# Start of the attention phase: inverse RMS read straight from PSUM, stack and ones initialisation moved to GpSimd, forget-gate steps respread over iteration 0

A Trainium2 kernel in raw Bass, reviewed for correctness before it was run.

## The reference

~~~python
import math
import jax, jax.numpy as jnp
from jax import lax
import numpy as np
D_MODEL = 1024
BATCH = 1
SEQ = 1024
DEPTH = 2
N_MIXERS = 2
N_CONV = (DEPTH + 1) // 2
N_ATTN = DEPTH // 2
CONV_WIDTH = 3
HEAD_DIM = 64
N_HEADS = D_MODEL // HEAD_DIM
Q_BLOCK = 128
RMS_EPS = 1e-6
kernel_name = "hybrid_shortconv_forgetting_attention"
def _rmsnorm(x, g):
    xf = x.astype(jnp.float32)
    inv = lax.rsqrt(jnp.mean(xf * xf, axis=-1, keepdims=True) + RMS_EPS)
    return (xf * inv * g.astype(jnp.float32)).astype(x.dtype)
def _short_conv_layer(x, norm_g, w_in, conv_w, w_out):
    h = _rmsnorm(x, norm_g)
    proj = jnp.einsum('bsd,de->bse', h, w_in)
    b_g, c_g, xin, z = jnp.split(proj, 4, axis=-1)
    u = c_g * xin
    y = lax.conv_general_dilated(
        u, conv_w[:, None, :].astype(u.dtype),
        window_strides=(1,), padding=[(CONV_WIDTH - 1, 0)],
        dimension_numbers=('NWC', 'WIO', 'NWC'),
        feature_group_count=D_MODEL)
    y = b_g * y * jax.nn.silu(z)
    return x + jnp.einsum('bse,ed->bsd', y, w_out)
def _forgetting_attention(q, k, v, log_f):
    S = q.shape[2]
    c = jnp.cumsum(log_f, axis=-1)
    scale = 1.0 / math.sqrt(HEAD_DIM)
    kpos = jnp.arange(S)
    neg = jnp.finfo(jnp.float32).min
    def block(i):
        start = i * Q_BLOCK
        qb = lax.dynamic_slice_in_dim(q, start, Q_BLOCK, axis=2)
        cb = lax.dynamic_slice_in_dim(c, start, Q_BLOCK, axis=2)
        s = jnp.einsum('bhqd,bhkd->bhqk', qb, k) * scale
        s = s + cb[..., :, None] - c[..., None, :]
        qpos = start + jnp.arange(Q_BLOCK)
        s = jnp.where(kpos[None, :] <= qpos[:, None], s, neg)
        p = jax.nn.softmax(s, axis=-1)
        return jnp.einsum('bhqk,bhkd->bhqd', p, v)
    out = lax.map(block, jnp.arange(S // Q_BLOCK))
    nb, b, h, qn, dh = out.shape
    return jnp.transpose(out, (1, 2, 0, 3, 4)).reshape(b, h, nb * qn, dh)
def _attn_layer(x, norm_g, w_in, b_f, q_g, k_g, w_out):
    B, S, D = x.shape
    h = _rmsnorm(x, norm_g)
    proj = jnp.einsum('bsd,de->bse', h, w_in)
    q = proj[..., 0 * D:1 * D]
    k = proj[..., 1 * D:2 * D]
    v = proj[..., 2 * D:3 * D]
    z = proj[..., 3 * D:4 * D]
    f_logit = proj[..., 4 * D:].astype(jnp.float32) + b_f.astype(jnp.float32)
    to_heads = lambda t: jnp.transpose(t.reshape(B, S, N_HEADS, HEAD_DIM), (0, 2, 1, 3))
    q = _rmsnorm(to_heads(q), q_g).astype(jnp.float32)
    k = _rmsnorm(to_heads(k), k_g).astype(jnp.float32)
    v = to_heads(v).astype(jnp.float32)
    log_f = jnp.transpose(jax.nn.log_sigmoid(f_logit), (0, 2, 1))
    o = _forgetting_attention(q, k, v, log_f)
    o = jnp.transpose(o, (0, 2, 1, 3)).reshape(B, S, D).astype(x.dtype)
    o = o * jax.nn.silu(z)
    return x + jnp.einsum('bse,ed->bsd', o, w_out)
def setup_inputs(seed: int = 0) -> dict:
    key = jax.random.key(seed)
    ks = jax.random.split(key, 12)
    D = D_MODEL
    s_d = D ** -0.5
    x = jax.random.normal(ks[0], (BATCH, SEQ, D), jnp.float32)
    conv_norm_g = 1.0 + 0.02 * jax.random.normal(ks[1], (N_CONV, D), jnp.float32)
    conv_w_in = jax.random.normal(ks[2], (N_CONV, D, 4 * D), jnp.float32) * s_d
    conv_w = jax.random.normal(ks[3], (N_CONV, CONV_WIDTH, D), jnp.float32) * (CONV_WIDTH ** -0.5)
    conv_w_out = jax.random.normal(ks[4], (N_CONV, D, D), jnp.float32) * s_d
    attn_norm_g = 1.0 + 0.02 * jax.random.normal(ks[5], (N_ATTN, D), jnp.float32)
    attn_w_in = jax.random.normal(ks[6], (N_ATTN, D, 4 * D + N_HEADS), jnp.float32) * s_d
    attn_b_f = jax.random.uniform(ks[7], (N_ATTN, N_HEADS), jnp.float32, 1.0, 4.0)
    attn_q_norm_g = 1.0 + 0.02 * jax.random.normal(ks[8], (N_ATTN, HEAD_DIM), jnp.float32)
    attn_k_norm_g = 1.0 + 0.02 * jax.random.normal(ks[9], (N_ATTN, HEAD_DIM), jnp.float32)
    attn_w_out = jax.random.normal(ks[10], (N_ATTN, D, D), jnp.float32) * s_d
    return {"x": x, "conv_norm_g": conv_norm_g, "conv_w_in": conv_w_in, "conv_w": conv_w,
            "conv_w_out": conv_w_out, "attn_norm_g": attn_norm_g, "attn_w_in": attn_w_in,
            "attn_b_f": attn_b_f, "attn_q_norm_g": attn_q_norm_g, "attn_k_norm_g": attn_k_norm_g,
            "attn_w_out": attn_w_out}
def reference(x, conv_norm_g, conv_w_in, conv_w, conv_w_out, attn_norm_g, attn_w_in,
              attn_b_f, attn_q_norm_g, attn_k_norm_g, attn_w_out):
    for i in range(DEPTH):
        j = i // N_MIXERS
        if i % N_MIXERS == 0:
            x = _short_conv_layer(x, conv_norm_g[j], conv_w_in[j], conv_w[j], conv_w_out[j])
        else:
            x = _attn_layer(x, attn_norm_g[j], attn_w_in[j], attn_b_f[j],
                            attn_q_norm_g[j], attn_k_norm_g[j], attn_w_out[j])
    return x
_drawn_inputs = setup_inputs
def setup_inputs(seed=0):
    import zlib
    import numpy as np
    out = dict(_drawn_inputs(seed))
    spreads = {}
    factors = {'attn_norm_g': 7.692, 'attn_q_norm_g': 8.0, 'attn_k_norm_g': 8.0}
    for name, (base, spread) in spreads.items():
        noise = np.random.default_rng([zlib.crc32(name.encode()), seed]).standard_normal(out[name].shape)
        drawn = base * np.exp(spread * noise) if base else spread * noise
        out[name] = __import__('jax').numpy.asarray(drawn.astype(out[name].dtype))
    for name, factor in factors.items():
        out[name] = (out[name] * factor).astype(out[name].dtype)
    return out
~~~

## The kernel before

This version passed the check below.

Parts that the change does not touch are left out, as marked.

~~~python
import concourse.bass as bass
from concourse import mybir
from contextlib import ExitStack
F32 = mybir.dt.float32
F32R = mybir.dt.float32r
BF16 = mybir.dt.bfloat16
ALU = mybir.AluOpType
ACT = mybir.ActivationFunctionType
AX = mybir.AxisListType
P = 128
D = 1024
S = 1024
KT = D // P
KH = KT // 2
NH = 16
DH = D // NH
PAIRS = NH // 2
HALF = S // 2
TAPS = 3
EPS = 1e-6
MASKED = -3.0e38
N_FORGET, N_AIN, N_AOUT = 0, 1, 4 * KT + 1
N_TILES = 5 * KT + 1
CONV_COLUMNS = [1, 2, 3, 0]
ATTN_COLUMNS = [0, 1, 3, 2]
B_PROJ, B_SCORE, B_PT, B_OUT, B_MISC = 0, 2, 4, 6, 7
PRODUCTS = 7
Q, G, E, F = 0, 1, 2, 3
BANK = (Q, G, E, Q, F, E, F)
OPENS = (True, True, True, False, True, False, False)
PER_STEP = 2 * PRODUCTS
CONV_STEPS = KT
RING = 5
ORDER = [0, 4, 1, 5, 2, 6, 3, 7]
BANKS = (0, 4, 1, 5, 2, 6, 3, 7)
B12_SLOT = 6
Y_SLOT = 3
STEPS = [(x, t) for x in range(2) for t in (3, 2, 1, 0)]
CHUNK0 = [0, 4, 7, 9, 10, 14, 17, 19]
CHUNKS = 20
# ... lines 41 to 44 left out
AHEAD = 4
def counted(value):
    return not isinstance(value, int) or value > 0
ENTRIES0 = 8
# ... lines 49 to 53 left out
ENTRIES = out_entry(KT, 0)
def group(sp, e):
    return 2 * (sp - 1) + e + 1
def hybrid(nc, x, w_cin, w_cout, w_ain, w_forget, w_aout, conv_gain, conv_taps, attn_gain, b_forget,
           q_gain, k_gain, out):
    x1_dram = nc.dram_tensor("x1_dram", [P, KT, S], F32, kind="Internal").ap()
    c_dram = nc.dram_tensor("c_dram", [NH, 4, S], F32, kind="Internal").ap()
    with ExitStack() as ctx:
        def sb(name, shape, dt=F32, where=ctx):
            return where.enter_context(nc.sbuf_tensor(name, shape, dt))
        def sem(name):
            return ctx.enter_context(nc.semaphore(name))
        ps = ctx.enter_context(nc.psum_tensor("ps", [P, 8, HALF], F32))
# ... lines 67 to 133 left out
        sq_raw = sb("sq_raw", [P, HALF], where=sq_ctx)
        sq_ctx.close()
        sq_lo = sb("sq_lo", [P, HALF], F32R)
        newton = sb("newton", [P, HALF])
        pt_lo = sb("pt_lo", [P, 2, HALF], F32R)
        forget_ctx = ExitStack()
        wf = sb("wf", [P, KT, 3 * NH], F32R, where=forget_ctx)
        wf_raw = sb("wf_raw", [P, KT, NH], where=forget_ctx)
        forget_ctx.close()
        w_raw = sb("w_raw", [P, 2, KT, P])
        w_hi0 = sb("w_hi0", [P, KT, P], F32R)
        w_lo0 = sb("w_lo0", [P, KT, P], F32R)
        osum = sb("osum", [P, HALF])
        sq_hi = sb("sq_hi", [P, HALF], F32R)
        y0 = sb("y0", [P, HALF])
        p_small = sb("p_small", [P, 2, 3 * P * 2])
        h_lo1 = sb("h_lo1", [P, KH, S], F32R)
        sb("ubuf_end", [P, 8])
        mbuf = sq2
        w_hi, w_lo = (w_hi0, w_hi1), (w_lo0, w_lo1)
        def hh(k):
            return h_hi[:, k, :]
        def hl(k):
            return (h_lo0, h_lo1)[k // KH][:, k % KH, :]
        s_const = sem("const_landed")
        s_ident = sem("identity_made")
        s_vconst = sem("constants_made")
        s_g1 = sem("conv_gain_landed")
        s_g1n = sem("conv_gain_scaled")
        s_x = [sem(f"x_landed{i}") for i in range(KT)]
        s_w0 = [sem(f"first_weights_landed{i}") for i in range(ENTRIES0)]
        s_raw = [sem(f"raw_landed{i}") for i in range(2)]
        s_rawo = [sem(f"out_weights_landed{i}") for i in range(2)]
        s_s = sem("weight_sums")
        s_ahi = sem("a_hi_made")
        s_alo = sem("a_lo_made")
        s_sqm = sem("squares_made")
# ... lines 171 to 185 left out
        s_c12 = sem("c12_made")
        s_c21 = sem("c21_made")
        s_gat = sem("gating_steps")
        s_gate = sem("gate_made")
        s_yhi = sem("y_hi_made")
        s_ylo = sem("y_lo_made")
        s_xr = [sem(f"x_reloaded{i}") for i in range(KT)]
        s_co = sem("out_units_done")
        s_x1 = sem("x1_made")
        s_xsq = sem("x1_squares_made")
        s_xsa = sem("x1_squares_added")
        s_hh = sem("h_hi_made")
        s_h = sem("h_ready")
        s_wraw = [sem(f"w_landed{i}") for i in range(2)]
        s_whi = sem("w_hi_made")
        s_wlo = sem("w_lo_made")
        s_unit = sem("units_done")
        s_ms = sem("mean_square_done")
        s_msr = sem("mean_square_read")
        s_rs0 = sem("rsqrt_guessed")
        s_inv = sem("inv_ready")
        s_spill = sem("x1_stored")
        s_clear = sem("stacks_cleared")
        s_f = sem("forget_steps")
        s_fa = sem("forget_act_steps")
        s_cst = sem("c_stored")
        s_crow = [sem(f"c_rows_landed{i}") for i in range(2)]
        s_qkraw = sem("qk_evacuated")
        s_vz = sem("vz_evacuated")
        s_qsq = sem("qk_squared")
        s_sqp = sem("head_squares_made")
        s_sql = sem("squares_lo_made")
        s_ssq = sem("head_square_done")
        s_guess = sem("head_rsqrt_guessed")
        s_qkn = sem("qk_normed")
        s_qhi = sem("stack_q_hi_made")
        s_khi = sem("stack_k_hi_made")
# ... lines 223 to 289 left out
        GATING = 6
        @block.sync
        def _(sp):
# ... lines 293 to 295 left out
            def load_first(i):
                kh, t = divmod(i, 4)
                sp.dma_start(first_source(i), w_cin[4 * ORDER[0] + t][:, kh * KH:(kh + 1) * KH, :])\
                    .then_inc(s_w0[i], 16)
            def load_raw(st, e):
                if st == 1:
                    sp.wait_ge(s_alo, ENTRIES0 - 2 + 2 * e)
                else:
                    sp.wait_ge(s_alo, entry(st - 1, PRODUCTS - 1, e) + 1)
                for t in range(2):
                    sp.dma_start(raw[:, e, t, :, :], w_cin[4 * ORDER[st] + 2 * e + t]).then_inc(s_raw[e], 16)
            def load_out(m):
                if m < 2:
# ... lines 309 to 312 left out
            def reload_x(m):
                sp.wait_ge(s_ylo, ORDER.index(m) + 1)
                sp.dma_start(xy[:, m, :], x[:, m, :]).then_inc(s_xr[m], 16)
            def load_w(src, n, slot, tile):
# ... lines 317 to 320 left out
            def spill(m):
                sp.wait_ge(s_x1, 2 * m + 2)
                sp.dma_start(x1_dram[:, m, :], xy[:, m, :]).then_inc(s_spill, 16)
            for i in range(4):
                load_x(i)
# ... lines 326 to 751 left out
        def _(act):
            A = nc.scalar.activation
# ... lines 754 to 782 left out
            def x_guess(h):
# ... lines 784 to 786 left out
                A(x_g[:, h, :], x_g[:, h, :], ACT.Exp, scale=-0.5).then_inc(s_xln, 1)
            def b_high(b, k, part=0):
                at = block_at(b, k)
                if b == B12_SLOT and part == 0:
                    act.wait_ge(s_hn[2], k + 1)
                    at = xy[:, k, halves(1)]
                elif b in (2, 3, 4, 6):
                    act.wait_ge(s_t2[(2, 3, 4, 6).index(b)], k + 1)
                else:
                    act.wait_ge(s_hn[(0, 1, 5).index(b) if b < 5 else 3], k + 1)
                if part:
                    act.wait_ge(s_prod, 4)
# ... lines 799 to 831 left out
            def x1_square(u):
# ... lines 833 to 835 left out
                if u >= 2:
                    act.wait_ge(s_xsa, u - 1)
                A(sq2[:, u % 2, :], xy[:, m, halves(h)], ACT.Square).then_inc(s_xsq, 1)
            def h_high(u):
                m, h = divmod(u, 2)
# ... lines 841 to 907 left out
            for m in range(KT):
                for i in (out_entry(m, 0) + RING, out_entry(m, 1) + RING):
                    if m == 0 and i < ENTRIES:
                        a_high(i)
                for h in range(2):
                    x1_square(2 * m + h)
                    h_high(2 * m + h)
                    if h == 0 and m:
                        for i in (out_entry(m, 0) + RING, out_entry(m, 1) + RING):
                            if i < ENTRIES:
                                a_high(i)
                if m == 2:
                    act.wait_ge(s_wraw[0], 16)
                    A(wf[:, :, 0:NH], wf_raw[:, :, :], ACT.Copy).then_inc(s_whi, 1)
                if m == 6:
                    act.wait_ge(s_alo, ENTRIES)
                    act.wait_ge(s_wraw[1], 16)
                    A(w_hi[1][:, :, :], w_raw[:, 1, :, :], ACT.Copy).then_inc(s_whi, 1)
            def rsqrt_guess():
                act.wait_ge(s_msr, 2)
                A(inv[:, :], mbuf.rearrange("p a n -> p (a n)"), ACT.Ln).then_inc(s_rs0, 1)
                act.wait_ge(s_rs0, 1)
                A(inv[:, :], inv[:, :], ACT.Exp, scale=-0.5).then_inc(s_rs0, 1)
            nc.scalar.preload_act_table_set("natural_log_exp_and_others")
            act.wait_ge(s_spill, 16 * KT)
            rsqrt_guess()
            def forget_low():
                act.wait_ge(s_unit, 2 * N_FORGET + 2)
                for h in range(2):
                    ins = A(p_big[0:NH, 1, halves(h)], ps[2 * NH:3 * NH, 4 + h, :], ACT.Copy)
                ins.then_inc(s_fc, 1)
            def forget(part):
                f = p_big[0:NH, 0, :]
                if part == 0:
                    act.wait_ge(s_f, 5)
                    A(f, f, ACT.Exp).then_inc(s_fa, 1)
                    act.wait_ge(s_fa, 1)
                    A(f, f, ACT.Ln, bias=1.0).then_inc(s_fa, 1)
                if part == 1:
                    act.wait_ge(s_f, 7)
                    A(pt_hi[0:NH, :, :], f.rearrange("p (a n) -> p a n", a=2), ACT.Copy).then_inc(s_fa, 1)
                if part == 2:
                    act.wait_ge(s_fa, 3)
# ... lines 951 to 980 left out
            def out_copy(it, i):
# ... lines 982 to 985 left out
                if counted(4 * pair + 2 * side + (0 if t == 2 else 1)):
                    act.wait_ge(s_y2, 4 * pair + 2 * side + (0 if t == 2 else 1))
                A(osum[r:r + DH, :], ps[DH:P, B_OUT, :], ACT.Copy).then_inc(s_oc, 1)
            def stack_q_hi(pair, side):
                own = slice(DH * side, DH * side + DH)
                act.wait_ge(s_qkn, 4 * pair + 2)
                if counted(16 * pair - 8 + 8 * side):
                    act.wait_ge(s_sc, 16 * pair - 8 + 8 * side)
                act.wait_ge(s_clear, 2)
                A(q1[own, side, :], qn[own, :], ACT.Copy)
                A(q2[own, side, :], qn[own, :], ACT.Copy).then_inc(s_qhi, 1)
            def stack_k_hi(pair, side):
                own = slice(DH * side, DH * side + DH)
# ... lines 999 to 1011 left out
            def iteration(it, proj, att, before):
                for i in range(8):
# ... lines 1014 to 1027 left out
                        v_split(it - 1, 0)
                        if proj:
                            stack_q_hi(it - 1, 1)
                    if not proj and i == 0:
                        for k in range(3):
                            y2_split(k, None)
                    if att and i == 1:
                        v_split(it - 1, 1)
                        if proj:
                            stack_k_hi(it - 1, 1)
                    if not proj and i == 1:
                        y2_split(4, None)
                    if not proj and i == 2:
                        stack_k_hi(it - 1, 1)
                    if proj and 2 <= i <= 5:
                        guess(it, i - 2)
                    if not att and i == 0:
                        forget_low()
                    if not att and i in (3, 5, 6):
                        forget((3, 5, 6).index(i))
                    if proj and i == (6 if att else 5):
                        stack_q_hi(it, 0)
                    if chunks > 2:
                        pt_split(own, at, 2)
                    if att:
                        softmax_exp(it, i, 1)
                    if chunks > 3:
                        pt_split(own, at, 3)
                    if proj and 1 <= i <= 4:
                        square(it, i - 1)
                    if proj and i == 7:
                        z_silu(it)
                    if proj and i == 6:
                        stack_k_hi(it, 0)
                    if not proj and i == 0:
                        y2_split(3, None)
                    if not proj and i == 1:
                        y2_split(5, None)
# ... lines 1066 to 1070 left out
            def guess(it, u):
                act.wait_ge(s_ssq, 4 * it + u + 1)
                if counted(4 * it + u):
                    act.wait_ge(s_qkn, 4 * it + u)
                A(y0[:, :], ps[:, B_MISC, :], ACT.Ln, bias=eps_col[:, :]).then_inc(s_guess, 1)
                act.wait_ge(s_guess, 8 * it + 2 * u + 1)
                A(y0[:, :], y0[:, :], ACT.Exp, scale=-0.5).then_inc(s_guess, 1)
# ... lines 1078 to 1086 left out
            def z_silu(it):
                act.wait_ge(s_vz, 4 * it + 2)
                A(y2[:, it, :], y2[:, it, :], ACT.Silu).then_inc(s_gz, 1)
                nc.scalar.preload_act_table_set("natural_log_exp_and_others")
            def w7_copy(m):
# ... lines 1092 to 1097 left out
            def y2_split(k, h):
                cols = slice(0, S) if h is None else halves(h)
                act.wait_ge(s_unit, 2 * N_AOUT)
                act.wait_ge(s_y2, 4 * k + 4)
                A(h_hi[:, k, cols], y2[:, k, cols], ACT.Copy).then_inc(s_y2h, 1)
            iteration(0, True, False, False)
            iteration(1, True, True, False)
# ... lines 1105 to 1115 left out
        def _(dve):
            v = nc.vector
            TT, TS, STT = v.tensor_tensor, v.tensor_scalar, v.scalar_tensor_tensor
            steps = [0]
            def own(ins):
                steps[0] += 1
                ins.then_inc(s_dve, 1)
                dve.wait_ge(s_dve, steps[0])
            v.memset(mean_d[:, :], 1.0 / D)
# ... lines 1125 to 1130 left out
            dve.wait_ge(s_g1, 16)
            TS(g1n[:, :], g1[:, :], -0.5, None, ALU.mult).then_inc(s_g1n, 1)
            def add_squares(n, c, step):
                dve.wait_ge(s_sqm, c + step + 1)
                if step == 2:
                    dve.wait_ge(s_sqp2, n)
                TT(x_sq[:, c, :], x_sq[:, c, :], x_sq[:, c + step, :], ALU.add).then_inc(s_sqp2, 1)
            def x_refine(h):
                dve.wait_ge(s_xln, 2 * h + 2)
# ... lines 1140 to 1142 left out
            def normed(m, h):
                STT(xy[:, m, halves(h)], xy[:, m, halves(h)], g1n[:, m:m + 1], ps[:, F + 4 * h, :],
                    ALU.mult, ALU.mult).then_inc(s_hn[m // KH + 2 * h if h == 0 else 2 + m // KH], 1)
            def b_low(b, k, part=0):
                dve.wait_ge(s_bhi[b], KH * part + k + 1)
                at = xy[:, k, halves(1)] if b == B12_SLOT and part == 0 else block_at(b, k)
                TT(b_lo[b][:, k, :], at, b_hi[b][:, k, :].bitcast(F32), ALU.subtract).then_inc(s_blo[b], 1)
# ... lines 1150 to 1170 left out
            def sums(sp, e):
# ... lines 1172 to 1175 left out
                a11, a21, a22 = (raw[:, e, t, h * KH:(h + 1) * KH, :] for t, h in ((0, 0), (1, 0), (1, 1)))
                TT(s_t[:, e, 0, :, :], a21, a22, ALU.add).then_inc(s_s, 1)
                dve.wait_ge(s_s, at + 1)
                TT(s_t[:, e, 1, :, :], s_t[:, e, 0, :, :], a11, ALU.subtract).then_inc(s_s, 1)
# ... lines 1180 to 1203 left out
            def c22(sp, e):
                at = group_at(sp, e)[3]
                dve.wait_ge(s_prod, entry(sp, 4, e) + 1)
                dve.wait_ge(s_v, group(sp, e))
                TT(at, ps[:, 4 * e + F, :], at, ALU.add).then_inc(s_c22, 1)
            def c12(sp, e):
                _, at, u, _ = group_at(sp, e)
                dve.wait_ge(s_prod, entry(sp, 5, e) + 1)
                TT(at, ps[:, 4 * e + E, :], u, ALU.add).then_inc(s_c12, 1)
            def c21(sp, e):
                at = group_at(sp, e)[2]
                dve.wait_ge(s_prod, entry(sp, 6, e) + 1)
                dve.wait_ge(s_c12, group(sp, e))
                TT(at, ps[:, 4 * e + F, :], at, ALU.add).then_inc(s_c21, 1)
            def conv(sp):
                j, at = ORDER[sp], GATING * sp
                if sp:
                    dve.wait_ge(s_c21, group(sp, 0))
                else:
                    dve.wait_ge(s_ev, 6)
                    dve.wait_ge(s_const, 16 * 7)
                TT(ubuf[:, 2:2 + S], ubuf[:, 2:2 + S], cbuf[:, :], ALU.mult).then_inc(s_gat, 1)
                for i in range(TAPS):
                    w = taps[:, TAPS - 1 - i, j:j + 1]
                    us = ubuf[:, 2 - i:2 - i + S]
                    dve.wait_ge(s_gat, at + 1 + i)
                    if i == 0:
                        TS(ca[:, :], us, w, None, ALU.mult).then_inc(s_gat, 1)
                    else:
                        STT(ca[:, :], us, w, ca[:, :], ALU.mult, ALU.add).then_inc(s_gat, 1)
            def gated(sp):
                j, at = ORDER[sp], GATING * sp
# ... lines 1236 to 1240 left out
                dve.wait_ge(s_gat, at + 4)
                TT(ca[:, :], ca[:, :], zbuf[:, :], ALU.mult).then_inc(s_gat, 1)
                dve.wait_ge(s_gat, at + 5)
                TT(xy[:, j, :], xy[:, j, :], ca[:, :], ALU.mult).then_inc(s_gat, 1)
            def y_low(m):
                dve.wait_ge(s_yhi, ORDER.index(m) + 1)
                TT(y_at(b_lo, m), xy[:, m, :].rearrange("p (a n) -> p a n", a=2), y_at(b_hi, m).bitcast(F32),
                   ALU.subtract).then_inc(s_ylo, 1)
            def x1_add(u):
                m, h = divmod(u, 2)
                dve.wait_ge(s_co, u + 1)
                dve.wait_ge(s_xr[m], 16)
                TT(xy[:, m, halves(h)], ps[:, BANKS[u % 8], :], xy[:, m, halves(h)], ALU.add).then_inc(s_x1, 1)
            def h_low(u):
                m, h = divmod(u, 2)
                dve.wait_ge(s_hh, u + 1)
                STT(hl(m)[:, halves(h)], xy[:, m, halves(h)], g2[:, m:m + 1],
                    hh(m)[:, halves(h)].bitcast(F32), ALU.mult, ALU.subtract).then_inc(s_h, 1)
            for n in range(4):
                add_squares(n, 2 * n, 1)
# ... lines 1261 to 1328 left out
                    y_low(ORDER[2])
                    y_low(ORDER[3])
                    y_low(ORDER[4])
                    y_low(ORDER[5])
                c21(sp, 0)
                conv(sp)
                c21(sp, 1)
                if sp + 1 == CONV_STEPS:
                    y_low(ORDER[6])
                gated(sp)
                if sp + 1 < CONV_STEPS:
                    late_sums(sp + 1)
            y_low(ORDER[7])
            x1_add(0)
            for u in range(1, 2 * KT):
                x1_add(u)
                h_low(u - 1)
            h_low(2 * KT - 1)
            def set_stacks(value, rows):
                for side in range(2):
                    r = DH * (1 - side)
                    for st in (q2, k2):
                        ins = v.memset(st[r:r + rows, side, :].bitcast(F32), value)
                ins.then_inc(s_clear, 1)
            dve.wait_ge(s_co, 2 * KT)
            set_stacks(0.0, DH)
            for h in range(2):
                dve.wait_ge(s_ms, h + 1)
                TS(mbuf[:, h, :], ps[:, 6 + h, :], EPS, None, ALU.add).then_inc(s_msr, 1)
            dve.wait_ge(s_rs0, 2)
            t = acc[:, :]
            own(TT(t, inv[:, :], inv[:, :], ALU.mult))
            own(STT(t, t, -0.5, mbuf.rearrange("p a n -> p (a n)"), ALU.mult, ALU.mult))
            own(STT(inv[:, :], t, 1.5, inv[:, :], ALU.add, ALU.mult))
            dve.wait_ge(s_spill, 16 * KT)
            def forget(part):
                f, m0, ones = p_big[0:NH, 0, :], p_big[0:NH, 1, :], y2[0:NH, KT - 1, :]
                if part == 0:
                    dve.wait_ge(s_fc, 1)
                    for h in range(2):
                        ins = TT(f[:, halves(h)], ps[0:NH, 4 + h, :], m0[:, halves(h)], ALU.add)
                    ins.then_inc(s_f, 1)
                    dve.wait_ge(s_f, 1)
                    TT(f, f, inv[0:NH, :], ALU.mult).then_inc(s_f, 1)
                    dve.wait_ge(s_f, 2)
                    TS(f, f, b_f[:, :], None, ALU.add).then_inc(s_f, 1)
                    dve.wait_ge(s_f, 3)
                    TS(m0, f, 0.0, None, ALU.min).then_inc(s_f, 1)
                    dve.wait_ge(s_f, 4)
                    STT(f, m0, 2.0, f, ALU.mult, ALU.subtract).then_inc(s_f, 1)
                if part == 1:
                    dve.wait_ge(s_spill, 16 * KT)
                    v.memset(ones, 1.0)
                    dve.wait_ge(s_fa, 2)
                    TT(m0, m0, f, ALU.subtract).then_inc(s_f, 1)
                    dve.wait_ge(s_f, 6)
                    v.tensor_tensor_scan(f, ones, m0, 0.0, ALU.mult, ALU.add).then_inc(s_f, 1)
                if part == 2:
                    dve.wait_ge(s_fa, 3)
                    TT(pt_lo[0:NH, :, :].rearrange("p a n -> p (a n)"), f,
                       pt_hi[0:NH, :, :].bitcast(F32).rearrange("p a n -> p (a n)"), ALU.subtract)\
                        .then_inc(s_f, 1)
            def row_max(it, i, par):
                pair = it - 1
                t = STEPS[i][1]
                w = keys(t, par)
                col = 2 * (i % 2) + par
                dve.wait_ge(s_sc, 16 * pair + 2 * i + par + 1)
                bank, end = (B_SCORE + 1, w // 2) if t >= 2 else (B_SCORE + par, w)
                own_block = ps[:, bank, end - P:end]
                TT(own_block, own_block, mask_bf[:, 0:P], ALU.add).then_inc(s_mk, 1)
                dve.wait_ge(s_mk, 16 * pair + 2 * i + par + 1)
                if t >= 2:
                    src, ax = ps[:, B_SCORE:B_SCORE + 2, 0:w // 2], AX.XY
                else:
                    src, ax = ps[:, B_SCORE + par, 0:w], AX.X
# ... lines 1405 to 1418 left out
            def out_sum(it, i):
                side, t = STEPS[i]
                r = DH * side
                dve.wait_ge(s_oc, 4 * (it - 1) + 2 * side + (1 if t == 2 else 2))
                TT(osum[r:r + DH, :], ps[0:DH, B_OUT, :], osum[r:r + DH, :], ALU.add).then_inc(s_os, 1)
            def out_gate(it, i):
                pair = it - 1
# ... lines 1426 to 1429 left out
                dst = y2[r:r + DH, pair, halves(1 if t == 2 else 0)]
                TT(dst, osum[r:r + DH, :], dst, ALU.mult).then_inc(s_y2, 1)
            def stack_q_lo(pair, side):
                o, r = DH * side, DH * (1 - side)
# ... lines 1434 to 1436 left out
            def v_low(pair, side):
                dve.wait_ge(s_vhi, 2 * pair + side + 1)
                TT(v_st[:, side, :, DH:P], ps[:, B_MISC, :].rearrange("p (k d) -> p k d", d=DH),
                   v_st[:, side, :, 0:DH].bitcast(F32), ALU.subtract).then_inc(s_vlo, 1)
            NEWTON = 3
            def refine(it, u, base, local, between=None):
                dst, ms = (qn, kn)[u // 2][:, halves(u % 2)], ps[:, B_MISC, :]
                dve.wait_ge(s_guess, 8 * it + 2 * u + 2)
                if counted(2 * it):
                    dve.wait_ge(s_vtr, 2 * it)
                TT(newton[:, :], y0[:, :], y0[:, :], ALU.mult).then_inc(s_dve, 1)
                dve.wait_ge(s_dve, base + local + 1)
                STT(ms, ms, EPS, newton[:, :], ALU.add, ALU.mult).then_inc(s_dve, 1)
                if between:
                    row_max(it, between, 0)
                dve.wait_ge(s_dve, base + local + 2)
                STT(ms, ms, 3.0, y0[:, :], ALU.subtract, ALU.mult).then_inc(s_dve, 1)
                dve.wait_ge(s_dve, base + local + 3)
                STT(dst, dst, (gq, gk)[u // 2][:, :], ms, ALU.mult, ALU.mult).then_inc(s_qkn, 1)
                return local + NEWTON
            def qk_evac(it, u):
# ... lines 1458 to 1465 left out
                TT((qn, kn)[u // 2][:, halves(u % 2)], ps[:, B_PROJ + u % 2, :],
                   inv[:, halves(u % 2)], ALU.mult).then_inc(s_qkraw, 1)
            def vz_evac(it, u):
                h = u % 2
# ... lines 1470 to 1475 left out
                else:
                    dst = y2[:, it, halves(h)]
                TT(dst, ps[:, B_PROJ + h, :], inv[:, halves(h)], ALU.mult).then_inc(s_vz, 1)
            def iteration(it, proj, att, before, base):
                local = 0
                for i in range(8):
# ... lines 1482 to 1493 left out
                    if att:
                        invert(it, i, 0)
                    for c in range(min(2, chunks)):
                        pt_low(own, at, c)
                    if att and i == 0:
                        v_low(it - 1, 0)
                    if not proj and i == 0:
                        y2_low(0)
                    if att:
                        row_max(it, i, 1)
                    if not proj and i == 1:
                        y2_low(4)
                    if att and proj and i == 0:
                        stack_q_lo(it - 1, 1)
                    if att and i == 1:
                        v_low(it - 1, 1)
                    for c in range(2, chunks):
                        pt_low(own, at, c)
                    if not att and i == 1:
                        dve.wait_ge(s_clear, 1)
                        set_stacks(1.0, 4)
                    if att and i and STEPS[i - 1][1] in (1, 3) and (i >= 2 or before):
                        out_gate(*((it, i - 2) if i >= 2 else (it - 1, 7)))
                    if att:
                        invert(it, i, 1)
                    if proj and 2 <= i <= 5:
                        local = refine(it, i - 2, base, local, i + 1 if att else None)
                    if not att and i in (2, 4, 5):
                        forget((2, 4, 5).index(i))
                    if proj and i == 7:
                        stack_q_lo(it, 0)
                    if not proj and i == 0:
                        y2_low(2)
                    if not proj and i == 1:
                        stack_q_lo(it - 1, 1)
                        y2_low(6)
                    if not proj and 2 <= i <= 4:
                        add_ahead(i - 2)
                    if chunks and STEPS[at][1] % 2 == 0:
                        out_sum(own, at)
                return local
            def y2_low(k):
                dve.wait_ge(s_y2h, k + 1)
                TT(hl(k), y2[:, k, :], hh(k).bitcast(F32), ALU.subtract).then_inc(s_y2v, 1)
            def add_ahead(u):
                m, h = divmod(u, 2)
                dve.wait_ge(s_unit, 2 * N_AOUT + u + 1)
# ... lines 1541 to 1544 left out
                TT(y2[:, m, halves(h)], ps[:, B_PROJ + h, :], (qn, kn)[m % 2][:, halves(h)],
                   ALU.add).then_inc(s_pre, 1)
            first = steps[0] + iteration(0, True, False, False, steps[0])
            per = iteration(1, True, True, False, first)
# ... lines 1549 to 1560 left out
            def add_out(m, h):
# ... lines 1562 to 1565 left out
                TT(y2[:, m, halves(h)], ps[:, bank, :], (qn, kn)[m % 2][:, halves(h)],
                   ALU.add).then_inc(s_or, 1)
            add_out(AHEAD, 0)
            add_out(AHEAD, 1)
            for u in range(2 * AHEAD):
# ... lines 1571 to 1573 left out
                TT(y2[:, m, halves(h)], ps[:, B_SCORE + u % 4, :], y2[:, m, halves(h)],
                   ALU.add).then_inc(s_fin, 1)
            for m in range(AHEAD + 1, KT):
                for h in range(2):
                    add_out(m, h)
        @block.gpsimd
        def _(pool):
            g = nc.gpsimd
            TT = g.tensor_tensor
            g.memset(ident[:, :], 0.0).then_inc(s_ident, 1)
            pool.wait_ge(s_ident, 1)
            g.affine_select(out=ident[:, :], in_=ident[:, :], compare_op=ALU.not_equal, fill=1.0, base=0,
                            pattern=[[-1, P]], channel_multiplier=1).then_inc(s_ident, 1)
            pool.wait_ge(s_vconst, 1)
            pool.wait_ge(s_ident, 2)
            g.affine_select(out=mask_bf[:, :], in_=mask_bf[:, :], compare_op=ALU.is_ge, fill=MASKED,
                            base=0, pattern=[[-1, P]], channel_multiplier=1)
            g.tensor_copy(ident_bf[:, :], ident[:, :]).then_inc(s_ident, 1)
            def a_low(i):
                pool.wait_ge(s_ahi, i + 1)
                TT(a_lo[:, i % RING, :, :], entry_source(i), a_hi[:, i % RING, :, :].bitcast(F32),
                   ALU.subtract).then_inc(s_alo, 1)
            def x1_sum(u):
                h = u % 2
                pool.wait_ge(s_xsq, u + 1)
                if u:
                    pool.wait_ge(s_xsa, u)
                TT(acc[:, halves(h)], acc[:, halves(h)], sq2[:, u % 2, :], ALU.add).then_inc(s_xsa, 1)
            for i in range(OUT0):
                a_low(i)
            pool.wait_ge(s_alo, OUT0)
            g.memset(acc[:, :], 0.0).then_inc(s_zero, 1)
            g.memset(wf[:, :, NH:2 * NH].bitcast(F32), 0.0).then_inc(s_wz, 1)
            for i in range(OUT0, OUT0 + RING):
                a_low(i)
            pool.wait_ge(s_zero, 1)
            for m in range(KT):
                after = [i for i in (out_entry(m, 0) + RING, out_entry(m, 1) + RING) if i < ENTRIES]
                if m == 0:
                    for i in after:
                        a_low(i)
                x1_sum(2 * m)
                if m:
                    for i in after:
                        a_low(i)
                x1_sum(2 * m + 1)
                if m == 2:
                    pool.wait_ge(s_whi, N_FORGET + 1)
                    TT(wf[:, :, 2 * NH:3 * NH], wf_raw[:, :, :], wf[:, :, 0:NH].bitcast(F32),
                       ALU.subtract).then_inc(s_wlo, 1)
                if m == 6:
                    pool.wait_ge(s_whi, N_AIN + 1)
                    TT(w_lo[1][:, :, :], w_raw[:, 1, :, :], w_hi[1][:, :, :].bitcast(F32),
                       ALU.subtract).then_inc(s_wlo, 1)
            def w_low(n, slot):
                pool.wait_ge(s_whi, n + 1)
                TT(w_lo[slot][:, :, :], w_raw[:, slot, :, :], w_hi[slot][:, :, :].bitcast(F32),
                   ALU.subtract).then_inc(s_wlo, 1)
            def normalise(it, i, par):
                pair = it - 1
                w = keys(STEPS[i][1], par)
                col = 2 * (i % 2) + par
                pool.wait_ge(s_rd, 16 * pair + 2 * i + par + 1)
                p = (p_big if i % 2 == 0 else p_small)[:, par, 0:w]
                TT(p, p, rdenom[:, col:col + 1].broadcast_to([P, w]), ALU.mult).then_inc(s_pn, 1)
            def square_lo(it, u):
                pool.wait_ge(s_qsq, 4 * it + u + 1)
                TT(sq_lo[:, :], sq_raw[:, :], sq_hi[:, :].bitcast(F32), ALU.subtract)\
                    .then_inc(s_sql, 1)
            def stack_k_lo(pair, side):
                r = DH * side
                pool.wait_ge(s_khi, 2 * pair + side + 1)
                TT(k2[r:r + DH, side, :], kn[r:r + DH, :], k1[r:r + DH, side, :].bitcast(F32),
                   ALU.subtract).then_inc(s_stk, 1)
                pool.wait_ge(s_stk, 2 * pair + side + 1)
            def y2_low(k):
                pool.wait_ge(s_y2h, k + 1)
                TT(hl(k), y2[:, k, :], hh(k).bitcast(F32), ALU.subtract).then_inc(s_y2l, 1)
            def iteration(it, proj, att):
                for i in range(8):
# ... lines 1654 to 1660 left out
                    if att and i == 1 and proj:
                        pool.wait_ge(s_pn, 16 * it - 13)
                        stack_k_lo(it - 1, 1)
                    if not proj and i == 0:
                        y2_low(1)
                    if not proj and i == 2:
                        pool.wait_ge(s_pn, 16 * it - 11)
                        stack_k_lo(it - 1, 1)
                    if proj and i == 7:
                        if att:
                            pool.wait_ge(s_pn, 16 * it - 1)
                        else:
                            pool.wait_ge(s_wlo, N_AIN + 4 * it + 5)
                        stack_k_lo(it, 0)
                    if att:
# ... lines 1676 to 1690 left out
def kernel(**inputs):
# ... lines 1692 to 1695 left out
    def tiles(w, blocks, order):
        w = w.reshape(KT, P, blocks, KT, P).transpose(3, 2, 1, 0, 4)[:, order]
        return w.reshape(KT * blocks, P, KT, P)
    def rows(v):
        return np.moveaxis(v.reshape(*v.shape[:-1], KT, P), -1, 0)
    w_a = inputs["attn_w_in"][0]
# ... lines 1702 to 1716 left out
    for name, a in laid_out.items():
        a = np.ascontiguousarray(a)
        arrays[f"in_{name}"] = a
        args.append(nc.dram_tensor(f"in_{name}", a.shape, mybir.dt.from_np(a.dtype), kind="ExternalInput").ap())
    args.append(nc.dram_tensor("out", (P, KT, S), F32, kind="ExternalOutput").ap())
# ... lines 1722 to 1725 left out
~~~

## The change

The change shortens the VectorE work between the last x1 unit and the first attention projections. ScalarE takes the `Ln`/`Exp` guess directly from PSUM banks 6 and 7 with the epsilon as its bias, and VectorE does one Newton step there, so `mbuf` and `s_msr` go away. GpSimd takes over clearing the `q2`/`k2` stacks, setting their rows of ones and filling the ones row for the scan. The forget-gate chain starts one slot earlier and its scan becomes a separate part.

~~~diff
--- before.py
+++ after.py
@@ -148,9 +148,8 @@
         y0 = sb("y0", [P, HALF])
         p_small = sb("p_small", [P, 2, 3 * P * 2])
         h_lo1 = sb("h_lo1", [P, KH, S], F32R)
         sb("ubuf_end", [P, 8])
-        mbuf = sq2
         w_hi, w_lo = (w_hi0, w_hi1), (w_lo0, w_lo1)
         def hh(k):
             return h_hi[:, k, :]
         def hl(k):
@@ -200,9 +199,8 @@
         s_whi = sem("w_hi_made")
         s_wlo = sem("w_lo_made")
         s_unit = sem("units_done")
         s_ms = sem("mean_square_done")
-        s_msr = sem("mean_square_read")
         s_rs0 = sem("rsqrt_guessed")
         s_inv = sem("inv_ready")
         s_spill = sem("x1_stored")
         s_clear = sem("stacks_cleared")
@@ -923,10 +921,11 @@
                     act.wait_ge(s_alo, ENTRIES)
                     act.wait_ge(s_wraw[1], 16)
                     A(w_hi[1][:, :, :], w_raw[:, 1, :, :], ACT.Copy).then_inc(s_whi, 1)
             def rsqrt_guess():
-                act.wait_ge(s_msr, 2)
-                A(inv[:, :], mbuf.rearrange("p a n -> p (a n)"), ACT.Ln).then_inc(s_rs0, 1)
+                act.wait_ge(s_ms, 2)
+                A(inv[:, :], ps[:, 6:8, :].rearrange("p a n -> p (a n)"), ACT.Ln, bias=eps_col[:, :])\
+                    .then_inc(s_rs0, 1)
                 act.wait_ge(s_rs0, 1)
                 A(inv[:, :], inv[:, :], ACT.Exp, scale=-0.5).then_inc(s_rs0, 1)
             nc.scalar.preload_act_table_set("natural_log_exp_and_others")
             act.wait_ge(s_spill, 16 * KT)
@@ -1042,10 +1041,10 @@
                     if proj and 2 <= i <= 5:
                         guess(it, i - 2)
                     if not att and i == 0:
                         forget_low()
-                    if not att and i in (3, 5, 6):
-                        forget((3, 5, 6).index(i))
+                    if not att and i in (2, 5, 6):
+                        forget((2, 5, 6).index(i))
                     if proj and i == (6 if att else 5):
                         stack_q_hi(it, 0)
                     if chunks > 2:
                         pt_split(own, at, 2)
@@ -1343,24 +1342,13 @@
             for u in range(1, 2 * KT):
                 x1_add(u)
                 h_low(u - 1)
             h_low(2 * KT - 1)
-            def set_stacks(value, rows):
-                for side in range(2):
-                    r = DH * (1 - side)
-                    for st in (q2, k2):
-                        ins = v.memset(st[r:r + rows, side, :].bitcast(F32), value)
-                ins.then_inc(s_clear, 1)
-            dve.wait_ge(s_co, 2 * KT)
-            set_stacks(0.0, DH)
-            for h in range(2):
-                dve.wait_ge(s_ms, h + 1)
-                TS(mbuf[:, h, :], ps[:, 6 + h, :], EPS, None, ALU.add).then_inc(s_msr, 1)
             dve.wait_ge(s_rs0, 2)
-            t = acc[:, :]
-            own(TT(t, inv[:, :], inv[:, :], ALU.mult))
-            own(STT(t, t, -0.5, mbuf.rearrange("p a n -> p (a n)"), ALU.mult, ALU.mult))
-            own(STT(inv[:, :], t, 1.5, inv[:, :], ALU.add, ALU.mult))
+            t, ms = acc[:, :], ps[:, 6:8, :].rearrange("p a n -> p (a n)")
+            own(STT(t, inv[:, :], -0.5, inv[:, :], ALU.mult, ALU.mult))
+            own(STT(ms, ms, EPS, t, ALU.add, ALU.mult))
+            own(STT(inv[:, :], ms, 1.5, inv[:, :], ALU.add, ALU.mult))
             dve.wait_ge(s_spill, 16 * KT)
             def forget(part):
                 f, m0, ones = p_big[0:NH, 0, :], p_big[0:NH, 1, :], y2[0:NH, KT - 1, :]
                 if part == 0:
@@ -1376,15 +1364,15 @@
                     TS(m0, f, 0.0, None, ALU.min).then_inc(s_f, 1)
                     dve.wait_ge(s_f, 4)
                     STT(f, m0, 2.0, f, ALU.mult, ALU.subtract).then_inc(s_f, 1)
                 if part == 1:
-                    dve.wait_ge(s_spill, 16 * KT)
-                    v.memset(ones, 1.0)
                     dve.wait_ge(s_fa, 2)
                     TT(m0, m0, f, ALU.subtract).then_inc(s_f, 1)
+                if part == 2:
+                    dve.wait_ge(s_clear, 3)
                     dve.wait_ge(s_f, 6)
                     v.tensor_tensor_scan(f, ones, m0, 0.0, ALU.mult, ALU.add).then_inc(s_f, 1)
-                if part == 2:
+                if part == 3:
                     dve.wait_ge(s_fa, 3)
                     TT(pt_lo[0:NH, :, :].rearrange("p a n -> p (a n)"), f,
                        pt_hi[0:NH, :, :].bitcast(F32).rearrange("p a n -> p (a n)"), ALU.subtract)\
                         .then_inc(s_f, 1)
@@ -1508,19 +1496,16 @@
                     if att and i == 1:
                         v_low(it - 1, 1)
                     for c in range(2, chunks):
                         pt_low(own, at, c)
-                    if not att and i == 1:
-                        dve.wait_ge(s_clear, 1)
-                        set_stacks(1.0, 4)
                     if att and i and STEPS[i - 1][1] in (1, 3) and (i >= 2 or before):
                         out_gate(*((it, i - 2) if i >= 2 else (it - 1, 7)))
                     if att:
                         invert(it, i, 1)
                     if proj and 2 <= i <= 5:
                         local = refine(it, i - 2, base, local, i + 1 if att else None)
-                    if not att and i in (2, 4, 5):
-                        forget((2, 4, 5).index(i))
+                    if not att and i in (1, 3, 4, 5):
+                        forget((1, 3, 4, 5).index(i))
                     if proj and i == 7:
                         stack_q_lo(it, 0)
                     if not proj and i == 0:
                         y2_low(2)
@@ -1624,8 +1609,20 @@
                 if m == 6:
                     pool.wait_ge(s_whi, N_AIN + 1)
                     TT(w_lo[1][:, :, :], w_raw[:, 1, :, :], w_hi[1][:, :, :].bitcast(F32),
                        ALU.subtract).then_inc(s_wlo, 1)
+            def set_stacks(value, rows):
+                for side in range(2):
+                    r = DH * (1 - side)
+                    for st in (q2, k2):
+                        ins = g.memset(st[r:r + rows, side, :].bitcast(F32), value)
+                ins.then_inc(s_clear, 1)
+            pool.wait_ge(s_co, 2 * KT)
+            set_stacks(0.0, DH)
+            pool.wait_ge(s_clear, 1)
+            set_stacks(1.0, 4)
+            pool.wait_ge(s_spill, 16 * KT)
+            g.memset(y2[0:NH, KT - 1, :], 1.0).then_inc(s_clear, 1)
             def w_low(n, slot):
                 pool.wait_ge(s_whi, n + 1)
                 TT(w_lo[slot][:, :, :], w_raw[:, slot, :, :], w_hi[slot][:, :, :].bitcast(F32),
                    ALU.subtract).then_inc(s_wlo, 1)
~~~

## The check

The check is the build for the chip, then a run in the instruction-level simulator with its race detector on. The run must end, and the outputs must be finite and agree with the reference within bounds. The ways it can end:

A. it passes
B. a data race: two accesses to the same memory (SBUF, PSUM or DRAM) that nothing orders, a PSUM bank conflict among them
C. a semaphore race: a wait that different increments can meet, or an increment or clear that is not ordered with a wait and can change what the wait sees
D. deadlock or hang: instructions wait on each other for ever, whether the build finds the cycle, the simulator stops, or the run times out
E. NaN or inf turns up in an output or on the way
F. wrong values: finite, but they differ from the reference by more than the check allows
G. a read of memory that was never written or still holds another tile's data, or an access out of bounds
H. the build refuses the kernel: no space, an operand or instruction that the hardware rules do not allow, or a check of the builder such as low-precision accumulation
I. the chip stops the program with an error

## The review, before the run

**Newton step.** `t = -0.5*inv*inv`, `ms = (ms+EPS)*t` and `inv = (ms+1.5)*inv` give the old formula. Each instruction has at most one PSUM input, and `own` waits after each.

**Banks 6 and 7.** PE writes them before `s_ms` reaches 2, and ScalarE waits `s_ms, 2`. VectorE waits `s_rs0, 2`, which follows both ACT instructions, so ScalarE and VectorE never overlap there. PE's next use of bank 7 is the head squares. Those depend on `qk_evac`, which multiplies by the finished `inv` and follows the in-place write on VectorE. Bank 6 is next used in iteration 1. A two-bank operand is contiguous, and the PSUM page of the Trainium skill limits only a matmul output to one bank.

**`eps_col`.** It is already the bias in `guess`. Its writer is hidden, but it is presumably among the early VectorE constants, and PE reads `mean_d` from that group before `s_ms`.

**`s_f`, `s_fa`.** Part 0 makes 1 to 5, part 1 makes 6, the scan makes 7 and part 3 makes 8. ACT still waits for 5 and 7. The order is DVE i=1, ACT i=2, DVE i=3 and 4, ACT i=5, DVE i=5. `guess(0,0)` precedes ACT's `forget(0)` at i=2 and needs only earlier evacuation work, so there is no cycle.

**`s_clear`.** Only Pool increments it: 1, 2, 3. `stack_q_hi` waits 2 and the scan waits 3. Only the last of four memsets carries the increment, a form Pool already uses for `mask_bf`/`ident_bf`. The 1.0 fill waits for the 0.0 fill.

**Deadlock.** Pool now waits `s_spill, 16*KT` before its first `w_low` for tile 2. ACT already had that wait before it could make the matching later `w_hi`, so Pool adds no new cycle.

**`q2`/`k2` clear on Pool.** The old code cleared them without waiting for the spill, so they do not lie on `xy`. `s_co, 2*KT` covers PE's reads of the out-projection operands. `h_hi` and `h_lo` are live in both phases and cannot overlap the stacks.

**The ones row: least trust.** Pool now runs `g.memset(y2[0:NH, KT-1, :], 1.0)` after `pool.wait_ge(s_spill, 16 * KT)`. The old code also put a spill wait directly before this memset. That says `y2` occupies the memory of `xy`, the buffer `spill(m)` stores from. The declarations are hidden, but the sizes agree (32 KiB per partition each) and SBUF has little room for both.

If the layouts coincide, `y2[0:16, 7, :]` is `xy[0:16, 7, :]`. Its last readers are not only `spill(7)`:
- VectorE runs `x1_add(15)`, `h_low(14)`, `h_low(15)` in that order. Both `h_low` calls read `xy[:, 7, ...]`.
- ACT runs `x1_square(15)`, then `h_high(15)`, which also reads `xy[:, 7, ...]`.

Pool's knowledge at the memset is `s_xsq` = 16, `s_co` = 16, `s_whi` = 2 and `s_spill` = 128. `spill(7)` itself waits only `s_x1` = 16, which `x1_add(15)` raises before both `h_low` reads. `s_xsq` = 16 is raised before `h_high(15)`. No visible wait by Pool on `s_h` or `s_hh` orders the memset after those reads.

The old memset sat on VectorE after `h_low(15)`, which itself waits `s_hh, 16`, and after the later `own` waits, which cover VectorE's own reads, so these waits supplied what is now missing. The store's latency probably hides the overlap in time and keeps values right, but a detector that follows ordering should report it.

**`inv`, a weaker relative.** `s_msr` also placed ACT's first write of `inv` after `h_low(15)`; `s_ms` from PE may not. This matters only if `inv` lies on `xy`.

The doubt is the hidden layout. If `y2[:, 7]` lies elsewhere, or over an earlier row of `xy`, the change is sound.

Chances: A 36, B 55, C 1, D 2, E 1, F 2, G 1, H 2, I 0.

Forecast: B

## The result

The version failed with a data race.

~~~text
RaceCondition: Serialization hazard (Pool instruction with Q7 core 4 writing SBUF partitions 64-79 then Pool instruction with Q7 core 0 writing SBUF partitions 64-79): the earlier instruction is Pool instruction #151 and engine Pool is only synchronized with Pool instructions through #150 when the current instruction issues; two Q7 cores both reading, or both writing, the same 16 SBUF partitions at the same time can corrupt data and hang the Pool engine (seen on trn2 hardware). Make the Pool engine wait for the earlier instruction's completion before it issues the current one.
Earlier instruction:
I-8602 :  PL TensorTensor wait:S[x1_squares_added]>=15 out=[dt.float32@acc_set+512:[[1024, 128], [1, 512]]] in=[dt.float32@acc_set+512:[[1024, 128], [1, 512]], dt.float32@sq2_set+512:[[1024, 128], [1, 512]]] op=AluOpType.add  update:S[x1_squares_added]++1
Current instruction:
I-8604 :  PL Memset wait:S[out_units_done]>=16 out=[dt.float32@q2_set+131072:[[2048, 64], [1, 1024]]] mode=Const constant=0 
~~~

## The repair

A later version passed the same check. Against the failing version:

~~~diff
--- before.py
+++ after.py
@@ -388,19 +388,19 @@
                         if t == 2:
                             if counted(16 * pair + 8):
                                 sp.wait_ge(s_sc, 16 * pair + 8)
                             if isinstance(it, int) and it == 0:
                                 continue
                             c_rows(0, it)
                     if isinstance(it, int) and it == 0:
                         store_c()
                         sp.wait_ge(s_cst, 64)
-                        sp.wait_ge(s_clear, 2)
+                        sp.wait_ge(s_clear, 8)
                         c_rows(0, it)
             iteration(0, True, False)
             iteration(1, True, True)
             with sp.Fori(2, PAIRS - 1) as it:
                 iteration(it, True, True)
             iteration(PAIRS - 1, True, True)
             iteration(PAIRS, False, True)
             def load_x1(m):
                 if m == 0:
@@ -984,19 +984,19 @@
                 act.wait_ge(s_pv, CHUNKS * pair + CHUNK0[i] + t + 1)
                 if counted(4 * pair + 2 * side + (0 if t == 2 else 1)):
                     act.wait_ge(s_y2, 4 * pair + 2 * side + (0 if t == 2 else 1))
                 A(osum[r:r + DH, :], ps[DH:P, B_OUT, :], ACT.Copy).then_inc(s_oc, 1)
             def stack_q_hi(pair, side):
                 own = slice(DH * side, DH * side + DH)
                 act.wait_ge(s_qkn, 4 * pair + 2)
                 if counted(16 * pair - 8 + 8 * side):
                     act.wait_ge(s_sc, 16 * pair - 8 + 8 * side)
-                act.wait_ge(s_clear, 2)
+                act.wait_ge(s_clear, 8)
                 A(q1[own, side, :], qn[own, :], ACT.Copy)
                 A(q2[own, side, :], qn[own, :], ACT.Copy).then_inc(s_qhi, 1)
             def stack_k_hi(pair, side):
                 own = slice(DH * side, DH * side + DH)
                 other = slice(DH * (1 - side), DH * (1 - side) + DH)
                 act.wait_ge(s_qkn, 4 * pair + 4)
                 if counted(16 * pair - 8 + 8 * side):
                     act.wait_ge(s_sc, 16 * pair - 8 + 8 * side)
                 A(k1[own, side, :], kn[own, :], ACT.Copy)
@@ -1362,19 +1362,19 @@
                     TS(f, f, b_f[:, :], None, ALU.add).then_inc(s_f, 1)
                     dve.wait_ge(s_f, 3)
                     TS(m0, f, 0.0, None, ALU.min).then_inc(s_f, 1)
                     dve.wait_ge(s_f, 4)
                     STT(f, m0, 2.0, f, ALU.mult, ALU.subtract).then_inc(s_f, 1)
                 if part == 1:
                     dve.wait_ge(s_fa, 2)
                     TT(m0, m0, f, ALU.subtract).then_inc(s_f, 1)
                 if part == 2:
-                    dve.wait_ge(s_clear, 3)
+                    dve.wait_ge(s_clear, 9)
                     dve.wait_ge(s_f, 6)
                     v.tensor_tensor_scan(f, ones, m0, 0.0, ALU.mult, ALU.add).then_inc(s_f, 1)
                 if part == 3:
                     dve.wait_ge(s_fa, 3)
                     TT(pt_lo[0:NH, :, :].rearrange("p a n -> p (a n)"), f,
                        pt_hi[0:NH, :, :].bitcast(F32).rearrange("p a n -> p (a n)"), ALU.subtract)\
                         .then_inc(s_f, 1)
             def row_max(it, i, par):
                 pair = it - 1
@@ -1604,30 +1604,33 @@
                 x1_sum(2 * m + 1)
                 if m == 2:
                     pool.wait_ge(s_whi, N_FORGET + 1)
                     TT(wf[:, :, 2 * NH:3 * NH], wf_raw[:, :, :], wf[:, :, 0:NH].bitcast(F32),
                        ALU.subtract).then_inc(s_wlo, 1)
                 if m == 6:
                     pool.wait_ge(s_whi, N_AIN + 1)
                     TT(w_lo[1][:, :, :], w_raw[:, 1, :, :], w_hi[1][:, :, :].bitcast(F32),
                        ALU.subtract).then_inc(s_wlo, 1)
-            def set_stacks(value, rows):
+            pool.wait_ge(s_co, 2 * KT)
+            pool.wait_ge(s_xsa, 2 * KT)
+            cleared = 0
+            for rows, value in ((DH, 0.0), (4, 1.0)):
                 for side in range(2):
                     r = DH * (1 - side)
                     for st in (q2, k2):
-                        ins = g.memset(st[r:r + rows, side, :].bitcast(F32), value)
-                ins.then_inc(s_clear, 1)
-            pool.wait_ge(s_co, 2 * KT)
-            set_stacks(0.0, DH)
-            pool.wait_ge(s_clear, 1)
-            set_stacks(1.0, 4)
+                        if cleared:
+                            pool.wait_ge(s_clear, cleared)
+                        g.memset(st[r:r + rows, side, :].bitcast(F32), value).then_inc(s_clear, 1)
+                        cleared += 1
+            pool.wait_ge(s_clear, 8)
             pool.wait_ge(s_spill, 16 * KT)
             g.memset(y2[0:NH, KT - 1, :], 1.0).then_inc(s_clear, 1)
+            pool.wait_ge(s_clear, 9)
             def w_low(n, slot):
                 pool.wait_ge(s_whi, n + 1)
                 TT(w_lo[slot][:, :, :], w_raw[:, slot, :, :], w_hi[slot][:, :, :].bitcast(F32),
                    ALU.subtract).then_inc(s_wlo, 1)
             def normalise(it, i, par):
                 pair = it - 1
                 w = keys(STEPS[i][1], par)
                 col = 2 * (i % 2) + par
                 pool.wait_ge(s_rd, 16 * pair + 2 * i + par + 1)
~~~

## Which parts matter

Each of these was run through the same check:

- the repair without its part at lines 397 to 397 (from `sp.wait_ge(s_clear, 2)`) of the failing version: passed the check
- the repair without its part at lines 993 to 993 (from `act.wait_ge(s_clear, 2)`) of the failing version: passed the check
- the repair without its part at lines 1371 to 1371 (from `dve.wait_ge(s_clear, 3)`) of the failing version: passed the check
- only the part of the repair at lines 1617 to 1625 (from `ins = g.memset(st[r:r + rows, side, :].bitcast(F32), value)`) of the failing version: deadlocked ("DeadlockException: Deadlock detected! / simulate(): machine quiescent with 21 timeline(s) still parked — deadlock: /   core 0 I-177: parked on SemWait { wait: SyncWait { sync_type: semaphore, id: 185, ant_name: Some("w_lo_made"), wait_mode: sem_ge_imm, wait_value: Some(3), wait_reg: None }, receive_overhead_ns: 0 }")
- the repair without its part at lines 1613 to 1613 (from `def set_stacks(value, rows):`) of the failing version: deadlocked ("DeadlockException: Deadlock detected! / simulate(): machine quiescent with 21 timeline(s) still parked — deadlock: /   core 0 I-177: parked on SemWait { wait: SyncWait { sync_type: semaphore, id: 185, ant_name: Some("w_lo_made"), wait_mode: sem_ge_imm, wait_value: Some(3), wait_reg: None }, receive_overhead_ns: 0 }")
- only the part of the repair at lines 397 to 397 (from `sp.wait_ge(s_clear, 2)`) of the failing version: failed with a data race, as before

## Why

**The fault.** The change moved the stack clears from VectorE to GpSimd. They follow the x1 loop with only `pool.wait_ge(s_co, 2 * KT)` in front of `set_stacks(0.0, DH)`. That wait is on another engine's progress; it says nothing about GpSimd's own last instruction.

- The earlier instruction waits `S[x1_squares_added]>=15` and writes `acc_set+512`. In `x1_sum(u)` the wait value is `u` and `h = u % 2`, so this is `x1_sum(15)`, over all 128 partitions.
- Its wait for 15 is met by the increment of `x1_sum(14)`. Nothing on GpSimd then waits for 16, so GpSimd is "only synchronized with Pool instructions through #150" while `x1_sum(15)` is #151.
- The current instruction writes `q2_set+131072` with row step 2048, and 131072 / 2048 = 64. It is the first memset: side 0, `r = DH * (1 - side)` = 64, partitions 64 to 127.

The bytes differ (`acc` against `q2`). The conflict is over cores and partitions. In the 128-partition add, core 4 writes partitions 64-79. In an instruction that starts at partition 64, the tool puts core 0 on those partitions. Core 0 may start the memset once its own share of the add is done, while core 4 is still writing. The old memsets were on VectorE, where no Q7 core is involved.

**What removes it.** `pool.wait_ge(s_xsa, 2 * KT)` needs the sixteenth increment, that of `x1_sum(15)`, and so orders the reported pair. It is a real wait on the producer's completion, as the message asks, so it cures rather than silences.

The rest of the GpSimd block gives each memset an increment, chains the memsets, and waits `s_clear, 8` and `s_clear, 9`. Before the next full-width `w_low`, the last waits cover the 4-row fills at partition 64. In the failing version no visible wait on a GpSimd count stood between those fills and `w_low`, which looks like the same hazard in the other direction. The check stopped at the first pair, so this was not run.

**What the partial runs decide.** No one of the renumberings at 397, 993 and 1371 is needed for the check: each can be left out on its own and the run passes. They keep the waits' meaning now that `s_clear` counts to 9. Why the old values still pass is not settled. Tile 2's `w_low` follows `pool.wait_ge(s_clear, 9)` in GpSimd's program, so the readers are probably ordered through the k projection, but lines of that chain are left out.

The two deadlocks come from how the repair was cut up. With `def set_stacks(value, rows):` kept and its calls removed, the function is never called. GpSimd reaches `pool.wait_ge(s_clear, 8)` with the count at 0. The third visible increment of `s_wlo`, from a `w_low` later in GpSimd's program, never comes. An instruction therefore stays parked on `w_lo_made` with value 3. These runs do not test `s_xsa` alone.

**Unrelated.** The Newton step in PSUM, the removal of `s_msr` and `mbuf`, and the respread forget parts all stay in the passing version. So does the `y2` memset after the spill wait.

**Not settled.** No run shows which of the waits between memsets are necessary. A smaller candidate would keep `set_stacks` and add the `s_xsa` wait before it and a wait for the last `s_clear` count after it (not run).

## On a chip

Possibly: the tool message says two Q7 cores writing the same 16 partitions at once can corrupt data and hang the Pool engine, "seen on trn2 hardware". The Trainium skill's GPSIMD Engine Reference supports the cause, that consecutive Pool instructions do not hold the cores back for one another, but the harm it names is a stale read across cores; the write-write harm, and core 0 being on partitions 64-79, which that page gives to core 4, rest on the message alone.

## The review in hindsight

The letter was right, the cause was not. The review chose "The ones row: least trust", on the guess that `y2` lies on `xy`. The repaired version keeps that memset behind the same spill wait, adds no wait on `s_h` or `s_hh`, and passes, so the check reports no race there.

What the review did not check is the pair in the report, `x1_sum(15)` and the first memset. What it said on GpSimd's internal order includes "Only the last of four memsets carries the increment, a form Pool already uses for `mask_bf`/`ident_bf`." That compares increments, not start partitions; the report does not fault the form itself. The two instructions in that comparison both cover all partitions, so each partition stays with one core. Two of each four new memsets start at partition 64 and two at partition 0.

The review also listed "Pool's knowledge at the memset" and left out GpSimd's own `s_xsa`. `x1_sum(15)` waits `s_xsa` only to 15, and no visible GpSimd wait asks for 16.

The visible code held the clue. `stack_k_lo`, another GpSimd instruction that can start at partition 64, is fenced on both sides by GpSimd's own counts: a wait such as `pool.wait_ge(s_pn, 16 * it - 13)` or `pool.wait_ge(s_wlo, N_AIN + 4 * it + 5)` before it, and `pool.wait_ge(s_stk, 2 * pair + side + 1)` after the add. The new memsets had no such fence before the first one or after the last.

## What to carry to other kernels

When work moves to GpSimd, compare the start partition of each instruction with those of the GpSimd instructions around it, not just the adjacent one, even when they touch different buffers. Where a start partition changes, for example from 0 over 128 rows to 64, look for a GpSimd wait or an explicit drain that covers the earlier GpSimd instruction's completion, for example a wait on its own semaphore at its full count. A wait on another engine's semaphore, or one count short, does not by itself order the Q7 cores.
